# Two transformer layers with gated linear attention, differential attention and gated FFN

A Trainium2 kernel in raw Bass, and a series of changes to it. Each change is traced through the code, then its result is given.

Each of the two layers of a `Fori(0, L)` loop normalizes eight tiles of 128 tokens, projects them, runs gated linear attention and differential attention, and ends with a gated feed-forward part; `out` holds the running activations between the steps. Sync streams weights, gpsimd moves the tiles of `out` and computes reciprocal square roots, and Tensor multiplies operands that are split into a high half (Scalar) and a low half (Vector). In the norm output, `norm_tr` transposes tile `t` into `pair(t % 4)`, which is two PSUM banks; `hT_v` scales and shifts its eight 128-column blocks into the `Fv4` slot `t % 4` of `F`. `hT_hi` then copies the slot to the high half of `hT`, and `hT_lo` writes the difference as the low half. Counting semaphores order the engines: `s_tr`, `s_v`, `s_hh` and `s_hl` count tiles in the norm, and `s_par` counts updates of the parameter columns `kept` and `cur`.

## The inputs

The reference program's inputs, by name, type and shape:

~~~text
x: float32 [1, 1024, 1024]
c: float32 [1, 1024]
w_mod: float32 [2, 1024, 6144]
b_mod: float32 [2, 6144]
norm_gains: float32 [2, 4, 1024]
w_in: float32 [2, 1024, 3088]
w_gla_gate: float32 [2, 16, 256]
b_gla_gate: float32 [2, 256]
gla_norm: float32 [2, 128]
diff_lambda: float32 [2, 4, 64]
diff_norm: float32 [2, 128]
rel_bias: float32 [32, 4]
w_out: float32 [2, 1024, 1024]
w_gate_up: float32 [2, 1024, 5632]
w_down: float32 [2, 2816, 1024]
~~~

## The kernel

This version passes the check below. Parts that the changes do not touch are left out, as marked.

~~~python
import math
import numpy as np
import concourse.bass as bass
from concourse import mybir
from contextlib import ExitStack
F32 = mybir.dt.float32
F32R = mybir.dt.float32r
ACT = mybir.ActivationFunctionType
ALU = mybir.AluOpType
AX = mybir.AxisListType
D = 1024
S = 1024
L = 2
P = 128
KT = D // P
NT = S // P
HALF = 512
LOW = 16
DK = 64
DV = 128
CH = 64
HEADS = 4
FF = -(-8 * D // (3 * 256)) * 256
JT = FF // P
W_IN = 3088
C_GQ, C_GK, C_GV, C_GR, C_GA, C_DQ, C_DV = 0, 256, 512, 1024, 1536, 1552, 2576
EPS = 1e-6
BUCKETS, MAX_DIST = 32, 128
MASKED = -3.0e38
NEAR = 2 * P
N_GA, N_GK0, N_WG, N_GK1, N_GQ0, N_GQ1 = range(6)
N_GV = 6
N_GR = N_GV + 4
N_DQK = N_GR + 4
N_DV = N_DQK + 8
N_OUT = N_DV + 4
N_FF = N_OUT + 2 * KT
N_DOWN = N_FF + 2 * JT
SLOTS = N_DOWN + 2 * JT
MODS = 6 * KT
SLOT = KT * P
assert SLOTS % 2 == 0
P_A, P_B, P_G = 0, 8, 16
P_GN, P_DN, P_LAM, P_BG, NPAR = 48, 49, 50, 51, 53
R_BM, R_GAIN, R_REST, NKEPT = 0, MODS, MODS + 4 * KT, MODS + 4 * KT + 5
MOD1 = 2 * KT
MOD2 = MODS - MOD1
MRING = 4
C_ID, C_MASK, C_LAM = 0, P, 2 * P
NCONST = 2 * P + 2 * L
NROW = 2 * (KT * 4) + 2 * L
def layer_constants():
    c = np.zeros((P, NCONST), np.float32)
    j, q = np.arange(P)[:, None], np.arange(P)[None, :]
    c[:, C_ID:C_ID + P] = j == q
    c[:, C_MASK:C_MASK + P] = (j <= q) & (j // CH == q // CH)
    for l in range(L):
        lam = 0.8 - 0.6 * math.exp(-0.3 * l)
        c[:, C_LAM + 2 * l] = lam
        c[:, C_LAM + 2 * l + 1] = 1.0 - lam
    exact = BUCKETS // 2
    hot = np.zeros((BUCKETS + 1, 3 * P), np.float32)
    for at in range(3 * P - 1):
        d = 2 * P - 1 - at
        n = max(d, 0)
        b = n if n < exact else min(BUCKETS - 1, exact + int(
            np.float32(np.log(np.float32(n) / np.float32(exact)))
            / np.float32(math.log(MAX_DIST / exact)) * np.float32(BUCKETS - exact)))
        hot[b, at] += 1.0
        hot[BUCKETS - 1, at] -= 1.0
        if d < 0:
            hot[BUCKETS, at] = 1.0
    return c, hot
def build(nc, x, c, w_mod, b_mod, gains, w_in, w_gate, b_gate, gla_norm, lam_w, diff_norm,
          rel_bias, w_out, w_gu, w_down, consts, onehot, skew, out):
    ctx = ExitStack()
    with ctx:
        def sb(name, shape, dt=F32):
            return ctx.enter_context(nc.sbuf_tensor(name, shape, dt))
        def sem(name):
            return ctx.enter_context(nc.semaphore(name))
# ... lines 82 to 84 left out
        F = sb("F", [P, JT * S])
        W = sb("W", [P, 5 * 1024])
        cst = sb("cst", [P, NCONST])
        ones = sb("ones", [P, P])
        kept = sb("kept", [P, L, NKEPT])
        cur = sb("cur", [P, NPAR])
        gaT = sb("gaT", [LOW, 2, S], F32R)
        cond = sb("cond", [P, KT])
# ... lines 93 to 95 left out
        ps = ctx.enter_context(nc.psum_tensor("ps", [P, 8, 512], F32))
# ... lines 97 to 99 left out
        Fp, Fat, Fbias = 16384, 20480, 21504
        Fx, Fxn, Fv4, Fj = 0, 8192, 16384, 20480
        gb = W[:, 0:1024]
        xt = [W[:, 1024:2048], W[:, 2048:3072]]
        wt = [W[:, 3072:4096], W[:, 4096:5120]]
        diag = W[:, 4096:5120].rearrange("p (k n) -> p k n", k=KT)
# ... lines 106 to 127 left out
        S_SS, S_MS, S_RS = 0, 24, 48
        S_GSS, S_GMS, S_GRS = 72, 76, 80
        A_NM, A_R, A_RI, A_CO = 0, 16, 32, 48
        s_cst, s_small, s_ones, s_mh = sem("s_cst"), sem("s_small"), sem("s_ones"), sem("s_mh")
        s_xcopy = sem("s_xcopy")
        s_raw = [sem("s_raw0"), sem("s_raw1")]
        s_hi, s_lo = sem("s_hi"), sem("s_lo")
        s_pe = sem("s_pe")
        s_rows, s_cols, s_cond = sem("s_rows"), sem("s_cols"), sem("s_cond")
        s_mf = [sem(f"s_mf{k}") for k in range(KT)]
        s_mfd = sem("s_mfd")
        s_mo = [sem(f"s_mo{r}") for r in range(MRING)]
        s_mn = [sem(f"s_mn{r}") for r in range(2)]
        s_mp, s_ma = sem("s_mp"), sem("s_ma")
        s_mod, s_modv, s_par = sem("s_mod"), sem("s_modv"), sem("s_par")
        s_lp, s_lr, s_le = sem("s_lp"), sem("s_lr"), sem("s_le")
        s_rx, s_rb, s_rbs, s_skew = sem("s_rx"), sem("s_rb"), sem("s_rbs"), sem("s_skew")
        s_cur = sem("s_cur")
        s_bias = sem("s_bias")
        s_xl = [sem(f"s_xl{i}") for i in range(4)]
        s_xr = [sem("s_xr0"), sem("s_xr1")]
        s_n1ss, s_n1ms, s_n1rs = sem("s_n1ss"), sem("s_n1ms"), sem("s_n1rs")
        s_yss, s_yms, s_yrs = sem("s_yss"), sem("s_yms"), sem("s_yrs")
        s_n2ss, s_n2ms, s_n2rs = sem("s_n2ss"), sem("s_n2ms"), sem("s_n2rs")
        s_y, s_yu = sem("s_y"), sem("s_yu")
        s_xs = sem("s_xs")
        s_st = [sem("s_st0"), sem("s_st1")]
        s_xn, s_tr, s_v = sem("s_xn"), sem("s_tr"), sem("s_v")
        s_hh, s_hl = sem("s_hh"), sem("s_hl")
        s_gah, s_gal = sem("s_gah"), sem("s_gal")
        s_zb, s_ab, s_ez, s_ln = sem("s_zb"), sem("s_ab"), sem("s_ez"), sem("s_ln")
        s_lg = sem("s_lg")
        s_tev = sem("s_tev")
        s_nt = sem("s_nt")
        s_gv, s_gr, s_dv = sem("s_gv"), sem("s_gr"), sem("s_dv")
        s_gz = sem("s_gz")
        s_gs0 = sem("s_gs0")
        s_gsc, s_gD, s_gE, s_gC = sem("s_gsc"), sem("s_gD"), sem("s_gE"), sem("s_gC")
        s_gA, s_gd, s_gU, s_gS = sem("s_gA"), sem("s_gd"), sem("s_gU"), sem("s_gS")
        s_gO, s_gsq, s_gss, s_gms = sem("s_gO"), sem("s_gsq"), sem("s_gss"), sem("s_gms")
        s_grs, s_gG, s_gvt = sem("s_grs"), sem("s_gG"), sem("s_gvt")
        s_oT, s_ov = sem("s_oT"), sem("s_ov")
        s_oh, s_ol = sem("s_oh"), sem("s_ol")
        s_qz, s_fin = sem("s_qz"), sem("s_fin")
        s_q, s_qk, s_ba, s_mx = sem("s_q"), sem("s_qk"), sem("s_ba"), sem("s_mx")
        s_ex, s_rc, s_co, s_ad = sem("s_ex"), sem("s_rc"), sem("s_co"), sem("s_ad")
        s_at, s_ate, s_pv = sem("s_at"), sem("s_ate"), sem("s_pv")
        s_asq, s_ams, s_ars, s_on = sem("s_asq"), sem("s_ams"), sem("s_ars"), sem("s_on")
        s_dg, s_gbp, s_gb = sem("s_dg"), sem("s_gbp"), sem("s_gb")
        s_yt = sem("s_yt")
        s_f1, s_f2 = sem("s_f1"), sem("s_f2")
        s_ah, s_al = sem("s_ah"), sem("s_al")
        block = ctx.enter_context(nc.Block())
        CREDIT = 2
        def raw_in(l, n):
            return l * (8 * SLOTS) + 16 * (n // 2 + 1)
        def kn(a):
            return a.rearrange("p (k n) -> p k n", k=KT)
        def tile_of_pairs(base, i, r):
            return F[:, base:base + 2 * S].rearrange("p (a n) -> p a n", a=2)[
                :, :, bass.ds(i * (2 * P) + r * P, P)]
        def head_of_hT(m, h):
            return hT[:, m].rearrange("p k s -> p (k s)")[:, bass.ds(h * S, S)]
        def own_share(m):
            if not 4 <= m < 16:
                return range(0)
            at = (0, 3, 6)[(m - 4) % 3] + (m - 4) // 3 * 8
            return range(at, at + (3, 3, 2)[(m - 4) % 3])
        cond_k = cond[:].unsqueeze(2).to_broadcast([P, KT, P])
        def groups_before(b):
            return b + max(0, b - 4)
        xv = out.rearrange("(t p) d -> p t d", p=P)
        def apart(eng):
            eng.nop(nofuse=True)
        @block.sync
        def _(sp):
            sp.dma_start(cst[:], consts).then_inc(s_cst, 16)
            at = 0
            for src in (gains.rearrange("l i (k p) -> (l i k) p", p=P), gla_norm, diff_norm,
                        b_gate.rearrange("l (k p) -> (l k) p", p=P),
                        c.rearrange("b (k p) -> (b k) p", p=P)):
                n = src.shape[0]
                sp.dma_start(rows_in[at:at + n, 0:P], src).then_inc(s_small, 16)
                at += n
            sp.dma_start(rows_in[0:L * MODS, P:2 * P],
                         b_mod.rearrange("l (k p) -> (l k) p", p=P)).then_inc(s_small, 16)
            sp.dma_start(lam_in,
                         lam_w.rearrange("l i d -> (l i d)")[None, :].to_broadcast([P, L * 4 * DK])
                         ).then_inc(s_small, 16)
            sp.dma_start(rel[0:BUCKETS], rel_bias).then_inc(s_small, 16)
            sp.dma_start(hot[0:BUCKETS + 1], onehot).then_inc(s_small, 16)
            mods = w_mod.rearrange("l (k p) c -> p l k c", p=P)
            for k in range(KT):
                sp.dma_start(mod_first[k], mods[:, 0, k, 0:MOD1 * P]).then_inc(s_mf[k], 16)
            sp.wait_ge(s_rbs, HEADS)
            sp.dma_start(skew.rearrange("h q j -> q h j"),
                         bias_rows.rearrange("p (h j) -> p h j", h=HEADS)
                         ).then_inc(s_skew, 16)
            win = w_in.rearrange("l (k p) c -> p l k c", p=P)
            wo = w_out.rearrange("l (k p) c -> p l k c", p=P)
            wgu = w_gu.rearrange("l (k p) c -> p l k c", p=P)
            wdn = w_down.rearrange("l (k p) c -> p l k c", p=P)
            sp.wait_ge(s_mfd, 1)
            with sp.Fori(0, L) as l:
                def load(g, r, dst, src):
                    sp.wait_ge(s_lo, g + 1)
                    apart(sp)
                    sp.dma_start(dst, src).then_inc(s_raw[r], 16)
                def columns(n, c0, w=P):
                    r = n % 2
                    load(l * SLOTS + n, r,
                         raw[:, r, 0:KT * w].rearrange("p (k n) -> p k n", k=KT),
                         win[:, l, :, bass.ds(c0, w)])
                def own_mods(share):
                    for q in share:
                        if q >= MRING:
                            sp.wait_ge(s_mod, l * MODS + q - MRING + 1)
                            apart(sp)
                        sp.dma_start(kn(own_ring[q % MRING]),
                                     mods[:, l, :, (MOD1 + q) * P:(MOD1 + q + 1) * P]
                                     ).then_inc(s_mo[q % MRING], 16)
                def ring_after(n):
                    return [q + MRING for q in own_share(n - 2) if q + MRING < MOD2]
                columns(N_GA, C_GA, LOW)
                columns(N_GK0, C_GK)
                load(l * SLOTS + N_WG, 0, raw[0:LOW, 0, 0:256], w_gate[l])
                columns(N_GK1, C_GK + P)
                sp.wait_ge(s_xn, l * 16 + 8)
                apart(sp)
                own_mods(range(MRING))
                columns(N_GQ0, C_GQ)
                columns(N_GQ1, C_GQ + P)
                def rows4(n0, c0):
                    for i in range(4):
                        n = n0 + i
                        load(l * SLOTS + n, n % 2,
                             raw[:, n % 2, :].rearrange("p (k n) -> p k n", k=2),
                             win[:, l, 2 * i:2 * i + 2, c0:c0 + 512])
                        own_mods(ring_after(n) if n < N_DQK else [])
                rows4(N_GV, C_GV)
                rows4(N_GR, C_GR)
# ... lines 269 to 275 left out
                for g in range(2):
                    with sp.Fori(0, KT // 2) as i:
                        for r in range(2):
                            load(l * SLOTS + i * 2 + (N_OUT + g * KT + r), r, raw[:, r, :],
                                 wo[:, l, i * 2 + r, :])
                def gate_up(j2, jj):
                    for r in range(2):
                        load(l * SLOTS + j2 * 4 + (N_FF + 2 * jj + r), r, kn(raw[:, r, :]),
                             wgu[:, l, :, bass.ds(j2 * (2 * P) + (jj * P + r * FF), P)])
                with sp.Fori(0, MOD1 // 2) as i:
                    for jj in range(2):
                        gate_up(i, jj)
                        sp.wait_ge(s_n2ss, l * 8 + 8)
                        apart(sp)
                        sp.wait_ge(s_mod, l * MODS + i * 2 + (MOD2 + jj - 1))
                        apart(sp)
                        sp.dma_start(kn(next_ring[jj]),
                                     mods[:, L - 1, :, bass.ds(i * (2 * P) + jj * P, P)]
                                     ).then_inc(s_mn[jj], 16)
                with sp.Fori(MOD1 // 2, JT // 2) as i:
                    for jj in range(2):
                        gate_up(i, jj)
                for g in range(2):
                    with sp.Fori(0, JT // 2) as i:
                        for r in range(2):
                            load(l * SLOTS + i * 2 + (N_DOWN + g * JT + r), r, raw[:, r, :],
                                 wdn[:, l, i * 2 + r, :])
        @block.gpsimd
        def _(pool):
            pool.dma_start(out, x).then_inc(s_xcopy, 16)
            nc.gpsimd.memset(mhalf[:], -0.5).then_inc(s_mh, 1)
            pool.wait_ge(s_mh, 1)
            pool.wait_ge(s_xcopy, 16)
            pool.wait_ge(s_cond, 1)
            def rsqrt(into, frm, w, done):
                nc.gpsimd.tensor_tensor(st[:, into:into + w], st[:, frm:frm + w],
                                        mhalf[:, 0:w], ALU.pow).then_inc(done, 1)
            def mod_product(w):
                nc.gpsimd.tensor_tensor(kn(w), kn(w), cond_k, ALU.mult).then_inc(s_mp, 1)
            def load_x():
                for i in range(4):
                    apart(pool)
                    pool.dma_start(F[:, 2048 * i:2048 * i + 2048].rearrange("p (t d) -> p t d", t=2),
                                   xv[:, 2 * i:2 * i + 2, :]).then_inc(s_xl[i], 16)
            def new_x(l, t):
                pool.wait_ge(s_xs, l * 16 + t + 1)
                apart(pool)
                pool.dma_start(xv[:, t, :], F[:, Fx + D * t:Fx + D * t + D]).then_inc(s_st[t % 2], 16)
                pool.wait_ge(s_n2ms, l * 8 + t + 1)
                rsqrt(S_RS + 16 + t, S_MS + 16 + t, 1, s_n2rs)
            with pool.Fori(0, L) as l:
# ... lines 327 to 360 left out
                for t in range(2):
                    apart(pool)
                    pool.dma_start(xt[t], xv[:, t, :]).then_inc(s_xr[t], 16)
                for t in range(NT):
                    pool.wait_ge(s_yms, l * 16 + 8 + t + 1)
                    rsqrt(S_RS + 8 + t, S_MS + 8 + t, 1, s_yrs)
                    if 1 <= t < NT - 1:
                        r = (t - 1) % 2
                        pool.wait_ge(s_st[r], l * 128 + 64 + 16 * ((t - 1) // 2 + 1))
                        apart(pool)
                        pool.dma_start(xt[r], xv[:, t + 1, :]).then_inc(s_xr[r], 16)
                    pool.wait_ge(s_xs, l * 16 + 8 + t + 1)
                    apart(pool)
                    pool.dma_start(xv[:, t, :], xt[t % 2]).then_inc(s_st[t % 2], 16)
                for r in range(2):
                    pool.wait_ge(s_st[r], l * 128 + 128)
        @block.scalar
        def _(act):
            def hi(l, n, np_=P, w=SLOT):
                r = n % 2
                act.wait_ge(s_raw[r], raw_in(l, n))
                act.wait_ge(s_pe, l * SLOTS + n + 1)
                nc.scalar.activation(wsp[0:np_, r, 0, 0:w], raw[0:np_, r, 0:w],
                                     ACT.Copy).then_inc(s_hi, 1)
            def hi_dyn(l, n0, i):
                r = n0 % 2
                act.wait_ge(s_raw[r], l * (8 * SLOTS) + i * 16 + 16 * (n0 // 2 + 1))
                act.wait_ge(s_pe, l * SLOTS + i * 2 + (n0 + 1))
                nc.scalar.activation(wsp[:, r, 0, :], raw[:, r, :], ACT.Copy).then_inc(s_hi, 1)
            def hi_ff(l, i, q):
                n0 = N_FF + q + 2
                r = n0 % 2
                act.wait_ge(s_raw[r], l * (8 * SLOTS) + i * 32 + 16 * (n0 // 2 + 1))
                act.wait_ge(s_pe, l * SLOTS + i * 4 + (n0 + 1))
                nc.scalar.activation(wsp[:, r, 0, :], raw[:, r, :], ACT.Copy).then_inc(s_hi, 1)
            def pair(r):
                return ps[:, 2 * r:2 * r + 2, :].rearrange("p a b -> p (a b)")
            act.wait_ge(s_cols, 1)
            nc.scalar.activation(cond[:], cols[:, 72:80], ACT.Silu).then_inc(s_cond, 1)
            act.wait_ge(s_lr, 1)
            nc.scalar.activation(ast[:, 4:8], ast[:, 0:4], ACT.Exp).then_inc(s_le, 1)
            with act.Fori(0, L) as l:
                hi(l, 0, P, KT * LOW)
                hi(l, 1)
                for i in range(4):
                    act.wait_ge(s_xl[i], l * 32 + 16)
                    for t in (2 * i, 2 * i + 1):
                        if t:
                            act.wait_ge(s_n1ss, l * 8 + t)
                        nc.scalar.activation(F[:, Fj:Fj + D], F[:, Fx + D * t:Fx + D * t + D],
                                             ACT.Square, accum_out=st[:, S_SS + t:S_SS + t + 1]
                                             ).then_inc(s_n1ss, 1)
                def hT_hi(c0, t):
                    act.wait_ge(s_v, l * 16 + c0 + t + 1)
                    nc.scalar.activation(hT[:, 0, :, t * P:t * P + P],
                                         F[:, Fv4 + D * (t % 4):Fv4 + D * (t % 4) + D]
                                         .rearrange("p (k n) -> p k n", k=KT),
                                         ACT.Copy).then_inc(s_hh, 1)
                for t in range(NT):
                    hT_hi(0, t)
                act.wait_ge(s_pe, l * SLOTS + 1 + CREDIT)
                hi(l, N_WG, LOW, 256)
                nc.scalar.activation(gaT[:, 0, :], pair(0)[0:LOW], ACT.Copy).then_inc(s_gah, 1)
                for n, dst in ((N_GK0, Fgk), (N_WG, None), (N_GK1, Fgk + S), (N_GQ0, Fgq),
                               (N_GQ1, Fgq + S)):
                    act.wait_ge(s_pe, l * SLOTS + n + 1 + CREDIT)
                    hi(l, n + 2)
                    if dst is not None:
                        b = {N_GK0: 1, N_GK1: 0, N_GQ0: 1, N_GQ1: 0}[n]
                        nc.scalar.activation(F[:, dst:dst + S], pair(b), ACT.Copy).then_inc(s_tev, 1)
                act.wait_ge(s_zb, l * 4 + 4)
                nc.scalar.activation(W[:, 0:2048], F[:, Flg:Flg + 2048], ACT.Abs).then_inc(s_ab, 1)
                act.wait_ge(s_ab, l + 1)
                nc.scalar.activation(W[:, 2048:4096], W[:, 0:2048], ACT.Exp, scale=-1.0
                                     ).then_inc(s_ez, 1)
                act.wait_ge(s_ez, l + 1)
                nc.scalar.activation(W[:, 0:2048], W[:, 2048:4096], ACT.Ln, bias=1.0
                                     ).then_inc(s_ln, 1)
                for n in range(N_GV, N_GV + 4):
# ... lines 440 to 442 left out
                for t in range(NT):
                    if t < NT - 1:
                        act.wait_ge(s_nt, l * 21 + 7 + t + 1)
                    else:
                        act.wait_ge(s_pe, l * SLOTS + N_GR + 4 + CREDIT)
                    nc.scalar.activation(F[:, Fg + 512 * t:Fg + 512 * t + 512], ps[:, t, :],
                                         ACT.Silu).then_inc(s_gr, 1)
                def gla_exps(i, r, at):
                    act.wait_ge(s_gD, at + 1)
                    C = tile_of_pairs(Flg, i, r)
                    nc.scalar.activation(We[0].rearrange("p (a n) -> p a n", a=2), C, ACT.Exp,
                                         scale=1.0 / 16.0)
                    nc.scalar.activation(We[1].rearrange("p (a n) -> p a n", a=2), C, ACT.Exp,
                                         scale=-1.0 / 16.0)
                    nc.scalar.activation(We[2], Wd, ACT.Exp, scale=-1.0 / 16.0).then_inc(s_gE, 1)
                def gla_tile(i, r, at, more):
                    act.wait_ge(s_gd, at + 1)
                    nc.scalar.activation(Wvt, F[:, bass.ds(i * 1024 + (Fv + r * 512), 512)],
                                         ACT.Copy).then_inc(s_gvt, 1)
                    hi_dyn(l, N_DQK + r + 2, i)
                    nc.scalar.activation(F[:, bass.ds(i * (2 * S) + (Fq + r * S), S)], pair(r),
                                         ACT.Copy).then_inc(s_tev, 1)
                    if more is not None:
# ... lines 466 to 477 left out
                def oT_hi(h, gain):
                    act.wait_ge(s_oT, l * 8 + h + 1)
                    nc.scalar.activation(hT[:, 0, h, :], pair(3), ACT.Copy,
                                         scale=cur[:, gain:gain + 1]).then_inc(s_oh, 1)
                for h in range(HEADS):
                    oT_hi(h, P_GN)
                with act.Fori(0, HEADS) as h:
# ... lines 485 to 490 left out
                    for m in range(2):
                        rows = slice(DK * m, DK * m + DK)
                        last = nc.scalar.activation(Wq[m][rows], F[rows, bass.ds(h * S + Fq, S)],
                                                    ACT.Copy, scale=DK ** -0.5)
                    last.then_inc(s_q, 1)
                    def exps(u):
                        b, m = u // 2, u % 2
                        n = (b + 1) * P
                        act.wait_ge(s_at, 1 + g0 + (groups_before(b - 1) if b >= 2 else 0))
                        act.wait_ge(s_mx, u0 + u + 1)
                        at = Fp + 2048 * (b % 2) + 1024 * m
# ... lines 502 to 505 left out
                    def probs(b, g):
                        j = groups_before(b) + g
                        w = min(512, (b + 1) * P - 512 * g)
                        act.wait_ge(s_at, 1 + g0 + j + 1)
                        act.wait_ge(s_pv, 1 + b0 + b)
                        nc.scalar.activation(F[:, Fat + 512 * g:Fat + 512 * g + w], ps[:, 6, 0:w],
                                             ACT.Copy).then_inc(s_ate, 1)
                    def outs(b):
                        act.wait_ge(s_pv, 1 + b0 + b + 1)
                        act.wait_ge(s_asq, 1 + b0 + b)
                        nc.scalar.activation(Wj, ps[:, 7, 0:DV], ACT.Square,
                                             accum_out=Wf[0][:, bass.ds(h * NT + b, 1)]
                                             ).then_inc(s_asq, 1)
                        nc.scalar.activation(F[:, bass.ds(h * S + (Fg + b * DV), DV)],
                                             ps[:, 7, 0:DV], ACT.Copy).then_inc(s_on, 1)
# ... lines 521 to 535 left out
                def scratch(ys, xs):
                    act.wait_ge(s_ate, 1 + l * 48 + 48)
                    if ys:
                        act.wait_ge(s_yss, l * 16 + ys)
                    if xs:
                        act.wait_ge(s_n2ss, l * 8 + xs)
                def new_y(j, t, junk):
                    if t % 4 < 3:
                        act.wait_ge(s_y, l * 12 + 3 * (j // 4) + t % 4 + 1)
                    else:
                        end = N_OUT + KT * (j // 4 + 1) if j < 8 else N_DOWN + JT * (j // 4 - 1)
                        act.wait_ge(s_pe, l * SLOTS + end + CREDIT)
                    nc.scalar.activation(junk, pair(t % 4), ACT.Square,
                                         accum_out=st[:, S_SS + 8 + t:S_SS + 9 + t]
                                         ).then_inc(s_yss, 1)
                def new_x(t):
                    act.wait_ge(s_xs, l * 16 + t + 1)
                    nc.scalar.activation(F[:, Fj:Fj + D], F[:, Fx + D * t:Fx + D * t + D],
                                         ACT.Square, accum_out=st[:, S_SS + 16 + t:S_SS + 17 + t]
                                         ).then_inc(s_n2ss, 1)
# ... lines 556 to 570 left out
                with act.Fori(0, JT // 2) as i:
                    for jj in range(2):
# ... lines 573 to 575 left out
                        nc.scalar.activation(W[:, 1024 + 1024 * jj:2048 + 1024 * jj],
                                             pair(2 * jj), ACT.Silu).then_inc(s_f1, 1)
                        hi_ff(l, i, 2 * jj + 1)
                def a_hi(g, k, r, count):
                    act.wait_ge(s_pe, count)
                    nc.scalar.activation(hT[:, 0, r, 0:HALF], F[:, k], ACT.Copy
                                         ).then_inc(s_ah, 1)
# ... lines 583 to 603 left out
        def _(dve):
            v = nc.vector
            def pair(r):
                return ps[:, 2 * r:2 * r + 2, :].rearrange("p a b -> p (a b)")
            def lo(l, n, np_=P, w=SLOT):
                r = n % 2
                dve.wait_ge(s_hi, l * SLOTS + n + 1)
                v.tensor_tensor(wsp[0:np_, r, 1, 0:w], raw[0:np_, r, 0:w],
                                wsp[0:np_, r, 0, 0:w].bitcast(F32), ALU.subtract).then_inc(s_lo, 1)
            def lo_dyn(l, n0, i):
                r = n0 % 2
                dve.wait_ge(s_hi, l * SLOTS + i * 2 + (n0 + 1))
                v.tensor_tensor(wsp[:, r, 1, :], raw[:, r, :], wsp[:, r, 0, :].bitcast(F32),
                                ALU.subtract).then_inc(s_lo, 1)
            def lo_ff(l, i, q):
                n0 = N_FF + q + 2
                r = n0 % 2
                dve.wait_ge(s_hi, l * SLOTS + i * 4 + (n0 + 1))
                v.tensor_tensor(wsp[:, r, 1, :], raw[:, r, :], wsp[:, r, 0, :].bitcast(F32),
                                ALU.subtract).then_inc(s_lo, 1)
# ... lines 624 to 652 left out
            for l in range(L):
# ... lines 654 to 663 left out
                last = v.tensor_copy(kept[:, l, o + P_BG:o + P_BG + 2],
                                     cols[:, 68 + 2 * l:70 + 2 * l])
            last.then_inc(s_par, 1)
            dve.wait_ge(s_par, 1)
            def norm_columns(s, m, gain):
                v.tensor_copy(cur[:, 24 * s + P_B:24 * s + P_B + KT], m[:, 0:KT])
                return v.scalar_tensor_tensor(cur[:, 24 * s + P_A:24 * s + P_A + KT],
                                              m[:, KT:2 * KT], 1.0, gain, ALU.add, ALU.mult)
            dve.wait_ge(s_mfd, 1)
            v.tensor_tensor(Wmod[:, 0:MOD1], ps[:, 0, 0:MOD1], kept[:, 0, R_BM:R_BM + MOD1],
                            ALU.add).then_inc(s_modv, 1)
            dve.wait_ge(s_modv, 1)
            norm_columns(0, Wmod, kept[:, 0, R_GAIN:R_GAIN + KT]).then_inc(s_par, 1)
            dve.wait_ge(s_skew, 16)
            dve.wait_ge(s_par, 2)
            with dve.Fori(0, L) as l:
                v.tensor_copy(cur[:, P_GN:NPAR], kept[:, l, R_REST:NKEPT]).then_inc(s_cur, 1)
                lo(l, 0, P, KT * LOW)
                lo(l, 1)
                dve.wait_ge(s_n1ss, l * 8 + 8)
                v.tensor_scalar(st[:, S_MS:S_MS + 8], st[:, S_SS:S_SS + 8], 1.0 / D, EPS,
                                ALU.mult, ALU.add).then_inc(s_n1ms, 1)
                dve.wait_ge(s_n1rs, l + 1)
                for t in range(NT):
                    v.tensor_scalar(F[:, Fxn + D * t:Fxn + D * t + D], F[:, Fx + D * t:Fx + D * t + D],
                                    st[:, S_RS + t:S_RS + t + 1], None, ALU.mult).then_inc(s_xn, 1)
                dve.wait_ge(s_cur, l + 1)
                def hT_v(c0, t):
                    dve.wait_ge(s_tr, l * 16 + c0 + t + 1)
                    a = P_A + (24 if c0 else 0)
                    for k in range(KT):
                        o = Fv4 + D * (t % 4) + P * k
                        last = v.tensor_scalar(F[:, o:o + P], pair(t % 4)[:, P * k:P * k + P],
                                               cur[:, a + k:a + k + 1], cur[:, a + KT + k:a + KT + k + 1],
                                               ALU.mult, ALU.add)
                    last.then_inc(s_v, 1)
                def hT_lo(c0, t):
                    dve.wait_ge(s_hh, l * 16 + c0 + t + 1)
                    v.tensor_tensor(hT[:, 1, :, t * P:t * P + P],
                                    kn(F[:, Fv4 + D * (t % 4):Fv4 + D * (t % 4) + D]),
                                    hT[:, 0, :, t * P:t * P + P].bitcast(F32),
                                    ALU.subtract).then_inc(s_hl, 1)
                def norm_out(c0):
                    for t in range(NT + 1):
                        if t < NT:
                            hT_v(c0, t)
                        if t:
                            hT_lo(c0, t - 1)
                norm_out(0)
                def lo_sums(m):
                    lo(l, m)
                    for q in own_share(m):
                        dve.wait_ge(s_mp, l * MODS + q + 1)
                        v.tensor_reduce(own_sum[q], own_ring[q % MRING].rearrange(
                            "p (k n) -> p n k", k=KT), AX.X, ALU.add).then_inc(s_mod, 1)
                lo(l, N_WG, LOW, 256)
                dve.wait_ge(s_gah, l + 1)
                v.tensor_tensor(gaT[:, 1, :], pair(0)[0:LOW], gaT[:, 0, :].bitcast(F32),
                                ALU.subtract).then_inc(s_gal, 1)
                lo_sums(N_GK0 + 2)
                lo_sums(N_WG + 2)
                for i in range(4):
                    o = Flg + 512 * i
                    v.tensor_scalar(F[:, o:o + 512], ps[:, 4 + i, :],
                                    cur[:, P_BG + i // 2:P_BG + i // 2 + 1], None,
                                    ALU.add).then_inc(s_zb, 1)
                lo_sums(N_GK1 + 2)
# ... lines 731 to 737 left out
                for t in range(NT):
                    if t < NT - 1:
                        dve.wait_ge(s_nt, l * 21 + t + 1)
                    else:
                        dve.wait_ge(s_pe, l * SLOTS + N_GV + 4 + CREDIT)
                    v.tensor_copy(F[:, Fv + 512 * t:Fv + 512 * t + 512], ps[:, t, :]
# ... lines 744 to 820 left out
                v.tensor_tensor(cur[:, 24 + P_G:24 + P_G + KT], Wmod[:, 3 * KT:4 * KT],
                                gains_l[:, 3 * KT:4 * KT], ALU.mult).then_inc(s_par, 1)
                dve.wait_ge(s_par, l * 2 + 3)
                apart(dve)
                with dve.Fori(0, NT // 2 - 1) as i:
# ... lines 826 to 839 left out
                def oT_lo(h, gain):
                    dve.wait_ge(s_oh, l * 8 + h + 1)
                    v.scalar_tensor_tensor(hT[:, 1, h, :], pair(3), cur[:, gain:gain + 1],
                                           hT[:, 0, h, :].bitcast(F32), ALU.mult,
                                           ALU.subtract).then_inc(s_ol, 1)
# ... lines 845 to 903 left out
                def gate_row(s):
                    for k in range(KT):
                        a = P_G + 24 * s + k
                        last = v.tensor_scalar(diag[:, k, :], ident, cur[:, a:a + 1], None, ALU.mult)
                    last.then_inc(s_dg, 1)
                    dve.wait_ge(s_gbp, l * 2 + s + 1)
                    v.tensor_copy(gb, pair(0)).then_inc(s_gb, 1)
                def y_mean(j, t):
                    dve.wait_ge(s_yss, l * 16 + j + 1)
                    v.tensor_scalar(st[:, S_MS + 8 + t:S_MS + 9 + t], st[:, S_SS + 8 + t:S_SS + 9 + t],
                                    1.0 / D, EPS, ALU.mult, ALU.add).then_inc(s_yms, 1)
                def y_add(j, t, tmp, xtile):
                    dve.wait_ge(s_yrs, l * 16 + j + 1)
                    if j >= 1:
                        dve.wait_ge(s_xs, l * 16 + j)
                    v.scalar_tensor_tensor(tmp, pair(t % 4), st[:, S_RS + 8 + t:S_RS + 9 + t], gb,
                                           ALU.mult, ALU.mult).then_inc(s_yu, 1)
                    dve.wait_ge(s_yu, 1 + l * 16 + j + 1)
                    v.tensor_tensor(xtile, xtile, tmp, ALU.add).then_inc(s_xs, 1)
                def x_norm(t):
                    dve.wait_ge(s_n2ss, l * 8 + t + 1)
                    v.tensor_scalar(st[:, S_MS + 16 + t:S_MS + 17 + t],
                                    st[:, S_SS + 16 + t:S_SS + 17 + t],
                                    1.0 / D, EPS, ALU.mult, ALU.add).then_inc(s_n2ms, 1)
                    dve.wait_ge(s_n2rs, l * 8 + t + 1)
                    v.tensor_scalar(F[:, Fxn + D * t:Fxn + D * t + D], F[:, Fx + D * t:Fx + D * t + D],
                                    st[:, S_RS + 16 + t:S_RS + 17 + t], None, ALU.mult
                                    ).then_inc(s_xn, 1)
                gate_row(0)
                dve.wait_ge(s_gb, l * 2 + 1)
# ... lines 934 to 950 left out
                def gate_up(i, jj):
                    lo_ff(l, i, 2 * jj)
                    lo_ff(l, i, 2 * jj + 1)
                    dve.wait_ge(s_f1, l * JT + i * 2 + (jj + 1))
                    dve.wait_ge(s_pe, l * SLOTS + i * 4 + (N_FF + 2 * jj + 2 + CREDIT))
                    v.tensor_tensor(F[:, bass.ds(i * 2048 + jj * 1024, 1024)],
                                    W[:, 1024 + 1024 * jj:2048 + 1024 * jj], pair(2 * jj + 1),
                                    ALU.mult).then_inc(s_f2, 1)
# ... lines 959 to 973 left out
                dve.wait_ge(s_modv, l * 2 + 3)
                norm_columns(0, Wmod, kept[:, L - 1, R_GAIN:R_GAIN + KT]).then_inc(s_par, 1)
                dve.wait_ge(s_par, l * 2 + 4)
                gate_row(1)
                dve.wait_ge(s_gb, l * 2 + 2)
                def a_lo(src, r, count):
                    dve.wait_ge(s_ah, count)
                    v.tensor_tensor(hT[:, 1, r, 0:HALF], F[:, src], hT[:, 0, r, 0:HALF].bitcast(F32),
                                    ALU.subtract).then_inc(s_al, 1)
                for r in range(2):
                    a_lo(slice(r * S, r * S + HALF), r, l * (2 * JT) + r + 1)
                for g in range(2):
# ... lines 986 to 995 left out
                    for i in range(4):
# ... lines 997 to 999 left out
                        dve.wait_ge(s_xr[t % 2], l * 64 + 16 * (t // 2 + 1))
                        y_add(8 + t, t, wt[0], xt[t % 2])
        @block.tensor
        def _(pe):
            mm = nc.tensor.matmul
            def pair(r):
                return ps[:, 2 * r:2 * r + 2, :].rearrange("p a b -> p (a b)")
            def three(o, a, b, start, stop):
                mm(o, a(0), b(0), start=start, stop=False)
                mm(o, a(0), b(1), start=False, stop=False)
                return mm(o, a(1), b(0), start=False, stop=stop)
            pe.wait_ge(s_cst, 16)
            pe.wait_ge(s_small, 16 * 9)
# ... lines 1013 to 1016 left out
            for h in range(HEADS):
                mm(ps[:, 2 + h, 0:3 * P], hot_bias[0:BUCKETS + 1, P * h:P * h + P],
                   hot[0:BUCKETS + 1], start=True, stop=True).then_inc(s_rb, 1)
            pe.wait_ge(s_cond, 1)
            for k in range(KT):
                pe.wait_ge(s_mf[k], 16)
                for j in range(MOD1):
                    last = mm(ps[:, 0, j:j + 1], mod_first[k][:, j * P:j * P + P],
                              cond[:, k:k + 1],
                              start=(k == 0 and j == 0), stop=(k == KT - 1),
                              skip_group_check=True)
            last.then_inc(s_mfd, 1)
            pe.wait_ge(s_ones, 1)
            pe.wait_ge(s_modv, 1)
            with pe.Fori(0, L) as l:
                def split(n):
                    pe.wait_ge(s_lo, l * SLOTS + n + 1 + CREDIT)
                def norm_tr(c0, t):
                    pe.wait_ge(s_xn, l * 16 + c0 + t + 1)
                    if t >= 4:
                        pe.wait_ge(s_v, l * 16 + c0 + t - 3)
                    elif c0:
                        pe.wait_ge(s_yu, 1 + l * 16 + 4 + t + 1)
                    else:
                        pe.wait_ge(s_yu, 1 + l * 16)
                    for k in range(KT):
                        o = Fxn + D * t + P * k
                        last = nc.tensor.transpose(pair(t % 4)[:, P * k:P * k + P], F[:, o:o + P], ident)
                    last.then_inc(s_tr, 1)
                for t in range(NT):
                    norm_tr(0, t)
                def columns(n_parity, b, halves=(0, 1), w=P, m=P):
                    r = n_parity
                    for hf in halves:
                        for k in range(KT):
                            last = three(pair(b)[0:m, HALF * hf:HALF * hf + HALF],
                                         lambda z: wsp[:, r, z, k * w:k * w + w],
                                         lambda z: hT[:, z, k, HALF * hf:HALF * hf + HALF],
                                         k == 0, k == KT - 1)
                    return last
                pe.wait_ge(s_hl, l * 16 + 8)
                split(N_GA)
                columns(0, 0, w=LOW, m=LOW).then_inc(s_pe, 1)
# ... lines 1060 to 1091 left out
                def free_gv(t):
                    pe.wait_ge(s_tev, l * 12 + 4)
                    pe.wait_ge(s_zb, l * 4 + 4)
# ... lines 1095 to 1148 left out
                def to_features(h, src):
                    if h:
                        pe.wait_ge(s_ol, 1 + l * 8 + h)
                    for t in range(NT):
                        last = nc.tensor.transpose(pair(3)[:, t * P:t * P + P], src(t), ident)
                    last.then_inc(s_oT, 1)
# ... lines 1155 to 1182 left out
                    def weighted(b):
                        pe.wait_ge(s_on, 1 + b0 + b)
                        pe.wait_ge(s_ate, 1 + g0 + groups_before(b + 1))
                        for t in range(b + 1):
                            last = mm(ps[:, 7, 0:DV], F[:, Fat + P * t:Fat + P * t + P],
                                      F[:, bass.ds(h * DV + (Fv + 512 * t), DV)],
                                      start=(t == 0), stop=(t == b))
                        last.then_inc(s_pv, 1)
# ... lines 1191 to 1207 left out
                def gate_row(s):
                    pe.wait_ge(s_dg, l * 2 + s + 1)
                    for k in range(KT):
                        last = mm(pair(0)[:, k * P:k * P + P], ones[:], diag[:, k, :],
                                  start=True, stop=True)
                    last.then_inc(s_gbp, 1)
                    pe.wait_ge(s_gb, l * 2 + s + 1)
# ... lines 1215 to 1230 left out
                    def free(i):
                        if g:
                            pe.wait_ge(s_yu, 1 + l * 16 + i + 1)
# ... lines 1234 to 1238 left out
                for t in range(NT):
                    norm_tr(8, t)
                pe.wait_ge(s_hl, l * 16 + 16)
                apart(pe)
                with pe.Fori(0, JT // 2) as i:
# ... lines 1244 to 1258 left out
                    def free(i):
                        if g:
                            pe.wait_ge(s_yu, 1 + l * 16 + 8 + i + 1)
                    def acts(r):
                        return lambda z, i: hT[:, z, r, i * P:i * P + P]
# ... lines 1264 to 1278 left out
_INS = ["x", "c", "w_mod", "b_mod", "norm_gains", "w_in", "w_gla_gate", "b_gla_gate", "gla_norm",
        "diff_lambda", "diff_norm", "rel_bias", "w_out", "w_gate_up", "w_down"]
def kernel(**inputs):
# ... lines 1282 to 1287 left out
    for name, a in given:
# ... lines 1289 to 1291 left out
        args.append(nc.dram_tensor(f"in_{name}", a.shape, F32, kind="ExternalInput").ap())
    args.append(nc.dram_tensor("bias_rows", (HEADS, P, 3 * P), F32, kind="Internal").ap())
    out = nc.dram_tensor("out_x", (S, D), F32, kind="ExternalOutput").ap()
# ... lines 1295 to 1299 left out
~~~

## The check

Each version is built for the chip and then run in the instruction-level simulator with its race detector on. The run must end, and the outputs must be finite and agree with the reference within bounds. A version can fail by a data race (a PSUM bank conflict among them), a semaphore race, a deadlock, NaN or inf, wrong values, a read of memory that it has not written, or a refusal by the build. The simulator fills memory that was never written with NaN and refuses most reads of bytes that still belong to an earlier tile.

## Change 1, to the kernel above

~~~diff
--- before.py
+++ after.py
@@ -46,6 +46,7 @@
 MOD1 = 2 * KT
 MOD2 = MODS - MOD1
 MRING = 4
+VK = 2
 C_ID, C_MASK, C_LAM = 0, P, 2 * P
 NCONST = 2 * P + 2 * L
 NROW = 2 * (KT * 4) + 2 * L
@@ -152,7 +153,7 @@
         s_y, s_yu = sem("s_y"), sem("s_yu")
         s_xs = sem("s_xs")
         s_st = [sem("s_st0"), sem("s_st1")]
-        s_xn, s_tr, s_v = sem("s_xn"), sem("s_tr"), sem("s_v")
+        s_xn, s_tr, s_v, s_va = sem("s_xn"), sem("s_tr"), sem("s_v"), sem("s_va")
         s_hh, s_hl = sem("s_hh"), sem("s_hl")
         s_gah, s_gal = sem("s_gah"), sem("s_gal")
         s_zb, s_ab, s_ez, s_ln = sem("s_zb"), sem("s_ab"), sem("s_ez"), sem("s_ln")
@@ -411,6 +412,20 @@
                                              ACT.Square, accum_out=st[:, S_SS + t:S_SS + t + 1]
                                              ).then_inc(s_n1ss, 1)
                 def hT_hi(c0, t):
+                    act.wait_ge(s_tr, l * 16 + c0 + t + 1)
+                    if t == 0:
+                        if c0 == 0:
+                            act.wait_ge(s_par, l * 2 + 2)
+                    if t >= 4:
+                        act.wait_ge(s_hl, l * 16 + c0 + t - 3)
+                    a = P_A + (24 if c0 else 0)
+                    for k in range(VK, KT):
+                        o = Fv4 + D * (t % 4) + P * k
+                        last = nc.scalar.activation(F[:, o:o + P], pair(t % 4)[:, P * k:P * k + P],
+                                                    ACT.Identity, scale=cur[:, a + k:a + k + 1],
+                                                    bias=cur[:, a + KT + k:a + KT + k + 1])
+                    last.then_inc(s_va, 1)
+                    act.wait_ge(s_va, l * 16 + c0 + t + 1)
                     act.wait_ge(s_v, l * 16 + c0 + t + 1)
                     nc.scalar.activation(hT[:, 0, :, t * P:t * P + P],
                                          F[:, Fv4 + D * (t % 4):Fv4 + D * (t % 4) + D]
@@ -691,7 +706,7 @@
                 def hT_v(c0, t):
                     dve.wait_ge(s_tr, l * 16 + c0 + t + 1)
                     a = P_A + (24 if c0 else 0)
-                    for k in range(KT):
+                    for k in range(VK):
                         o = Fv4 + D * (t % 4) + P * k
                         last = v.tensor_scalar(F[:, o:o + P], pair(t % 4)[:, P * k:P * k + P],
                                                cur[:, a + k:a + k + 1], cur[:, a + KT + k:a + KT + k + 1],
@@ -1035,6 +1050,7 @@
                     pe.wait_ge(s_xn, l * 16 + c0 + t + 1)
                     if t >= 4:
                         pe.wait_ge(s_v, l * 16 + c0 + t - 3)
+                        pe.wait_ge(s_va, l * 16 + c0 + t - 3)
                     elif c0:
                         pe.wait_ge(s_yu, 1 + l * 16 + 4 + t + 1)
                     else:
~~~

The change divides the eight blocks of the norm output between engines: `hT_v` keeps blocks below `VK = 2` on Vector, and `hT_hi` computes the rest on Scalar under a new semaphore `s_va`. Two things are to be checked: whether Scalar's reads of `cur` come after the writes that `s_par` counts, and whether Vector and Scalar never access one PSUM bank of `pair(t % 4)` at once.

For `c0 == 0`, Scalar reads `cur` columns 2 to 7 and 10 to 15, which `norm_columns(0, ...)` writes. Before the loop `s_par` receives two increments, the second from that call; each layer adds two more, as `dve.wait_ge(s_par, l * 2 + 3)` and `dve.wait_ge(s_par, l * 2 + 4)` show. So `act.wait_ge(s_par, l * 2 + 2)` passes only when this layer's columns are written, and the first place holds for the first norm.

`pair(r)` is banks `2r` and `2r + 1`, each of 512 fp32 columns, and block `k` starts at column `128k`. Blocks 0 to 3 lie in the first bank. With `VK = 2`, `hT_v` reads blocks 0 and 1, while Scalar reads blocks 2 to 7, so blocks 2 and 3 share Vector's bank.

At `t = 0` both engines start on the same `s_tr` count, and Scalar's `s_v` wait stands after its loop. Vector's read of block 1 and Scalar's read of block 2 therefore use bank 0, on all 128 partitions, with no order. The Trainium skill's PSUM page states that two reading engines collide there even at disjoint columns, and that reads then return wrong data.

Verdict: it fails with a data race.

Result: the version failed with a data race.

~~~text
PsumBankConflict: PSUM bank conflict (core 0): Activation READ(ps) and the earlier DVE READ(ps) both use PSUM bank 0, partitions 0-31, and nothing orders them: the earlier instruction is DVE instruction #40 and engine Activation is only synchronized with DVE instructions through #31. Two engines may not access one 2048-byte PSUM bank within the same 32-partition quadrant at the same time, reads included and whether or not their bytes overlap (here partitions 0-127 on DVE and 0-127 on Activation): the bank is one single-ported RAM per partition and the hardware does not arbitrate. On trn2 the NEFF runs to completion and NRT reports TRAINIUM_NC_ERROR_TYPE_PSUM_COLLISION (NRT_EXEC_COMPLETED_WITH_ERR, code 1004), a colliding read can return corrupted data and a colliding Activation or DVE write is mostly dropped; measured for every pairing of a PE write, an Activation read or write and a DVE read or write in one block, clean across quadrants and across banks. Order the two with a semaphore wait, or put them on different banks. (neuron-cc's scheduler fences such pairs, in a pass concourse does not run; Tile serializes the accesses to each PSUM bank.)
[cut]
~~~

## Change 2, to the kernel above

~~~diff
--- before.py
+++ after.py
@@ -46,6 +46,7 @@
 MOD1 = 2 * KT
 MOD2 = MODS - MOD1
 MRING = 4
+VK = 4
 C_ID, C_MASK, C_LAM = 0, P, 2 * P
 NCONST = 2 * P + 2 * L
 NROW = 2 * (KT * 4) + 2 * L
@@ -152,7 +153,7 @@
         s_y, s_yu = sem("s_y"), sem("s_yu")
         s_xs = sem("s_xs")
         s_st = [sem("s_st0"), sem("s_st1")]
-        s_xn, s_tr, s_v = sem("s_xn"), sem("s_tr"), sem("s_v")
+        s_xn, s_tr, s_v, s_va = sem("s_xn"), sem("s_tr"), sem("s_v"), sem("s_va")
         s_hh, s_hl = sem("s_hh"), sem("s_hl")
         s_gah, s_gal = sem("s_gah"), sem("s_gal")
         s_zb, s_ab, s_ez, s_ln = sem("s_zb"), sem("s_ab"), sem("s_ez"), sem("s_ln")
@@ -411,6 +412,20 @@
                                              ACT.Square, accum_out=st[:, S_SS + t:S_SS + t + 1]
                                              ).then_inc(s_n1ss, 1)
                 def hT_hi(c0, t):
+                    act.wait_ge(s_tr, l * 16 + c0 + t + 1)
+                    if t == 0:
+                        if c0 == 0:
+                            act.wait_ge(s_par, l * 2 + 2)
+                    if t >= 4:
+                        act.wait_ge(s_hl, l * 16 + c0 + t - 3)
+                    a = P_A + (24 if c0 else 0)
+                    for k in range(VK, KT):
+                        o = Fv4 + D * (t % 4) + P * k
+                        last = nc.scalar.activation(F[:, o:o + P], pair(t % 4)[:, P * k:P * k + P],
+                                                    ACT.Identity, scale=cur[:, a + k:a + k + 1],
+                                                    bias=cur[:, a + KT + k:a + KT + k + 1])
+                    last.then_inc(s_va, 1)
+                    act.wait_ge(s_va, l * 16 + c0 + t + 1)
                     act.wait_ge(s_v, l * 16 + c0 + t + 1)
                     nc.scalar.activation(hT[:, 0, :, t * P:t * P + P],
                                          F[:, Fv4 + D * (t % 4):Fv4 + D * (t % 4) + D]
@@ -1035,6 +1050,7 @@
                     pe.wait_ge(s_xn, l * 16 + c0 + t + 1)
                     if t >= 4:
                         pe.wait_ge(s_v, l * 16 + c0 + t - 3)
+                        pe.wait_ge(s_va, l * 16 + c0 + t - 3)
                     elif c0:
                         pe.wait_ge(s_yu, 1 + l * 16 + 4 + t + 1)
                     else:
~~~

The change adds a Scalar loop to `hT_hi` that computes blocks `VK = 4` to `KT - 1` of the norm output, counted by `s_va`, and leaves the loop in `hT_v` as printed. Two things are to be checked: whether each block of the `Fv4` slot has one writer or ordered writers, and whether the reads of `pair(t % 4)` by the two engines are kept apart by bank.

`hT_v` still runs `for k in range(KT)`, so Vector writes `F[:, o:o + P]` for blocks 0 to 7. The Scalar loop runs `range(VK, KT)`, blocks 4 to 7, with the same `o = Fv4 + D * (t % 4) + P * k`. Both start behind the same `s_tr` count; Scalar's `s_v` wait comes only after its loop, and `hT_v` does not wait for `s_va`. Blocks 4 to 7 of each slot have two unordered writers.

On the reading side, `pair(t % 4)` is two banks of 512 fp32 columns, and blocks 4 to 7 fill the second. Vector reads both banks and Scalar reads the second. At `t = 0` Scalar's read of block 4 and Vector's reads of blocks 4 to 7 all fall in bank 1, across 128 partitions, with nothing between them.

Scalar's instruction for block 4 carries both faults, and it reads its PSUM input before it writes `F`, so the bank is met first. By the Trainium skill's PSUM page the hardware does not arbitrate such reads and raises a collision error.

Verdict: it fails with a data race.

Result: the version failed with a data race.

~~~text
PsumBankConflict: PSUM bank conflict (core 0): Activation READ(ps) and the earlier DVE READ(ps) both use PSUM bank 1, partitions 0-31, and nothing orders them: the earlier instruction is DVE instruction #46 and engine Activation is only synchronized with DVE instructions through #31. Two engines may not access one 2048-byte PSUM bank within the same 32-partition quadrant at the same time, reads included and whether or not their bytes overlap (here partitions 0-127 on DVE and 0-127 on Activation): the bank is one single-ported RAM per partition and the hardware does not arbitrate. On trn2 the NEFF runs to completion and NRT reports TRAINIUM_NC_ERROR_TYPE_PSUM_COLLISION (NRT_EXEC_COMPLETED_WITH_ERR, code 1004), a colliding read can return corrupted data and a colliding Activation or DVE write is mostly dropped; measured for every pairing of a PE write, an Activation read or write and a DVE read or write in one block, clean across quadrants and across banks. Order the two with a semaphore wait, or put them on different banks. (neuron-cc's scheduler fences such pairs, in a pass concourse does not run; Tile serializes the accesses to each PSUM bank.)
[cut]
~~~

## Change 3, to the kernel above

~~~diff
--- before.py
+++ after.py
@@ -46,6 +46,7 @@
 MOD1 = 2 * KT
 MOD2 = MODS - MOD1
 MRING = 4
+VK = 4
 C_ID, C_MASK, C_LAM = 0, P, 2 * P
 NCONST = 2 * P + 2 * L
 NROW = 2 * (KT * 4) + 2 * L
@@ -152,7 +153,7 @@
         s_y, s_yu = sem("s_y"), sem("s_yu")
         s_xs = sem("s_xs")
         s_st = [sem("s_st0"), sem("s_st1")]
-        s_xn, s_tr, s_v = sem("s_xn"), sem("s_tr"), sem("s_v")
+        s_xn, s_tr, s_v, s_va = sem("s_xn"), sem("s_tr"), sem("s_v"), sem("s_va")
         s_hh, s_hl = sem("s_hh"), sem("s_hl")
         s_gah, s_gal = sem("s_gah"), sem("s_gal")
         s_zb, s_ab, s_ez, s_ln = sem("s_zb"), sem("s_ab"), sem("s_ez"), sem("s_ln")
@@ -411,6 +412,20 @@
                                              ACT.Square, accum_out=st[:, S_SS + t:S_SS + t + 1]
                                              ).then_inc(s_n1ss, 1)
                 def hT_hi(c0, t):
+                    act.wait_ge(s_tr, l * 16 + c0 + t + 1)
+                    if t == 0:
+                        if c0 == 0:
+                            act.wait_ge(s_par, l * 2 + 2)
+                    if t >= 4:
+                        act.wait_ge(s_hl, l * 16 + c0 + t - 3)
+                    a = P_A + (24 if c0 else 0)
+                    for k in range(VK, KT):
+                        o = Fv4 + D * (t % 4) + P * k
+                        last = nc.scalar.activation(F[:, o:o + P], pair(t % 4)[:, P * k:P * k + P],
+                                                    ACT.Identity, scale=cur[:, a + k:a + k + 1],
+                                                    bias=cur[:, a + KT + k:a + KT + k + 1])
+                    last.then_inc(s_va, 1)
+                    act.wait_ge(s_va, l * 16 + c0 + t + 1)
                     act.wait_ge(s_v, l * 16 + c0 + t + 1)
                     nc.scalar.activation(hT[:, 0, :, t * P:t * P + P],
                                          F[:, Fv4 + D * (t % 4):Fv4 + D * (t % 4) + D]
@@ -691,7 +706,7 @@
                 def hT_v(c0, t):
                     dve.wait_ge(s_tr, l * 16 + c0 + t + 1)
                     a = P_A + (24 if c0 else 0)
-                    for k in range(KT):
+                    for k in range(VK):
                         o = Fv4 + D * (t % 4) + P * k
                         last = v.tensor_scalar(F[:, o:o + P], pair(t % 4)[:, P * k:P * k + P],
                                                cur[:, a + k:a + k + 1], cur[:, a + KT + k:a + KT + k + 1],
~~~

The change gives blocks below `VK = 4` of the norm output to `hT_v` and the others to a Scalar loop in `hT_hi` that increments `s_va`; `norm_tr` is not edited. Two things are to be checked: whether Scalar overwrites an `Fv4` slot only after `hT_lo` has read it, and whether `norm_tr` transposes into `pair(t % 4)` only after Scalar has read the earlier tile.

A slot of `Fv4` is used again four tiles later. From `t = 4`, Scalar waits `act.wait_ge(s_hl, l * 16 + c0 + t - 3)`, and `hT_lo(c0, t - 4)`, whose subtraction reads the slot, is the instruction that brings `s_hl` to that count. The slot is safe.

For PSUM, take `c0 = 0` and tile 0 in `pair(0)`. Vector reads blocks 0 to 3 in bank 0 and raises `s_v` to `l * 16 + 1`. Scalar reads blocks 4 to 7 in bank 1 and raises `s_va`. `norm_tr(0, 4)` writes all eight blocks of `pair(0)` after two waits: `s_xn`, which Vector raised for all tiles before `hT_v` began, and `s_v` at `l * 16 + 1`.

Vector issues `hT_v(0, 0)` ahead of `hT_lo(0, 0)`, its first wait on `s_hh`, so that `s_v` count says nothing of Scalar's loop. Tensor can write block 4 of tile 4 into bank 1 while Scalar still reads tile 0 there: the bank collides, and Scalar can pick up the wrong tile.

Verdict: it fails with a data race.

Result: the version failed with a data race.

~~~text
PsumBankConflict: PSUM bank conflict (core 0): PE WRITE(ps) and the earlier Activation READ(ps) both use PSUM bank 1, partitions 0-31, and nothing orders them: the earlier instruction is Activation instruction #16 and engine PE is only synchronized with Activation instructions through #12. Two engines may not access one 2048-byte PSUM bank within the same 32-partition quadrant at the same time, reads included and whether or not their bytes overlap (here partitions 0-127 on Activation and 0-127 on PE): the bank is one single-ported RAM per partition and the hardware does not arbitrate. On trn2 the NEFF runs to completion and NRT reports TRAINIUM_NC_ERROR_TYPE_PSUM_COLLISION (NRT_EXEC_COMPLETED_WITH_ERR, code 1004), a colliding read can return corrupted data and a colliding Activation or DVE write is mostly dropped; measured for every pairing of a PE write, an Activation read or write and a DVE read or write in one block, clean across quadrants and across banks. Order the two with a semaphore wait, or put them on different banks. (neuron-cc's scheduler fences such pairs, in a pass concourse does not run; Tile serializes the accesses to each PSUM bank.)
[cut]
~~~

## Change 4, to the kernel above

~~~diff
--- before.py
+++ after.py
@@ -194,6 +194,8 @@
             at = (0, 3, 6)[(m - 4) % 3] + (m - 4) // 3 * 8
             return range(at, at + (3, 3, 2)[(m - 4) % 3])
         cond_k = cond[:].unsqueeze(2).to_broadcast([P, KT, P])
+        def new_tile(t):
+            return xt[t % 2] if t < 4 else F[:, Fx + D * t:Fx + D * t + D]
         def groups_before(b):
             return b + max(0, b - 4)
         xv = out.rearrange("(t p) d -> p t d", p=P)
@@ -219,6 +221,9 @@
             mods = w_mod.rearrange("l (k p) c -> p l k c", p=P)
             for k in range(KT):
                 sp.dma_start(mod_first[k], mods[:, 0, k, 0:MOD1 * P]).then_inc(s_mf[k], 16)
+            for k in range(KT):
+                sp.wait_ge(s_mf[k], 16)
+            sp.dma_start(out, x).then_inc(s_xcopy, 16)
             sp.wait_ge(s_rbs, HEADS)
             sp.dma_start(skew.rearrange("h q j -> q h j"),
                          bias_rows.rearrange("p (h j) -> p h j", h=HEADS)
~~~

The change defines a helper `new_tile` and has the sync engine, after the `s_mf` waits, copy `x` to `out` with an increment of `s_xcopy`. Two things are to be checked: whether this copy is ordered against gpsimd's own copy and every later access of `out`, and whether `pool.wait_ge(s_xcopy, 16)` still proves that the data it guards has landed.

Gpsimd begins with `pool.dma_start(out, x).then_inc(s_xcopy, 16)`. The new line issues the same 4 MiB copy from sync, behind eight `s_mf` waits that concern only sync's own weight loads of 1 MiB each; ahead of the copy sync waits on nothing else. `load_x` on gpsimd reads `xv`, a view of `out`, and raises `s_xl[i]`, which Scalar needs in layer 0.

The waits allow this order: gpsimd's copy lands, `s_xcopy` reaches 16, `s_cond` is set, and the load reads `out`; sync then passes `s_mf` and writes `out`. The Trainium skill's DMA page gives only a waited completion semaphore as an order between DMAs, and sync waited on no `s_xl`. Write and read race.

The two copies are unordered as well, but in this sequence the load is the later access that sync's write meets. The count suffers too: `s_xcopy` gets 32 from two DMAs, engine by engine, so 16 can be parts of both. The load may then read rows that neither has landed, which harms a chip although both carry the same bytes.

Verdict: it fails with a data race.

Result: the version failed with a data race.

~~~text
RaceCondition: Single-core race (core 0)
WRITE(out_x) without proper synchronization with prior op READ(out_x) that updates s_xl0 to 16, but this WRITE only waited on s_xl0 >= 0. Both are SDMA packets (numbered per (queue, engine) ring, over the whole run, in the order their producers registered them): prior is packets on SWDGE queue 0 (qPoolDynamic) engines 0,1,2,3,4,5,6,7,8,9,10,11,12,13,14,15 (#1 on engine 0); current is packets on HWDGE queue of SP (qSPDynamicHW) engines 0,1,2,3,4,5,6,7,8,9,10,11,12,13,14,15 (#18 on engine 0): different DMA queues, and nothing but a waited semaphore orders packets across queues. Remedy: wait the  [cut]
[cut]
~~~

## Change 5, to the kernel above

This one passes the check and is taken as given; later changes start from it.

~~~diff
--- before.py
+++ after.py
@@ -46,6 +46,7 @@
 MOD1 = 2 * KT
 MOD2 = MODS - MOD1
 MRING = 4
+VK = 4
 C_ID, C_MASK, C_LAM = 0, P, 2 * P
 NCONST = 2 * P + 2 * L
 NROW = 2 * (KT * 4) + 2 * L
@@ -152,7 +153,7 @@
         s_y, s_yu = sem("s_y"), sem("s_yu")
         s_xs = sem("s_xs")
         s_st = [sem("s_st0"), sem("s_st1")]
-        s_xn, s_tr, s_v = sem("s_xn"), sem("s_tr"), sem("s_v")
+        s_xn, s_tr, s_v, s_va = sem("s_xn"), sem("s_tr"), sem("s_v"), sem("s_va")
         s_hh, s_hl = sem("s_hh"), sem("s_hl")
         s_gah, s_gal = sem("s_gah"), sem("s_gal")
         s_zb, s_ab, s_ez, s_ln = sem("s_zb"), sem("s_ab"), sem("s_ez"), sem("s_ln")
~~~

## Change 6, on top of change 5

~~~diff
--- before.py
+++ after.py
@@ -412,6 +412,20 @@
                                              ACT.Square, accum_out=st[:, S_SS + t:S_SS + t + 1]
                                              ).then_inc(s_n1ss, 1)
                 def hT_hi(c0, t):
+                    act.wait_ge(s_tr, l * 16 + c0 + t + 1)
+                    if t == 0:
+                        if c0 == 0:
+                            act.wait_ge(s_par, l * 2 + 2)
+                    if t >= 4:
+                        act.wait_ge(s_hl, l * 16 + c0 + t - 3)
+                    a = P_A + (24 if c0 else 0)
+                    for k in range(VK, KT):
+                        o = Fv4 + D * (t % 4) + P * k
+                        last = nc.scalar.activation(F[:, o:o + P], pair(t % 4)[:, P * k:P * k + P],
+                                                    ACT.Identity, scale=cur[:, a + k:a + k + 1],
+                                                    bias=cur[:, a + KT + k:a + KT + k + 1])
+                    last.then_inc(s_va, 1)
+                    act.wait_ge(s_va, l * 16 + c0 + t + 1)
                     act.wait_ge(s_v, l * 16 + c0 + t + 1)
                     nc.scalar.activation(hT[:, 0, :, t * P:t * P + P],
                                          F[:, Fv4 + D * (t % 4):Fv4 + D * (t % 4) + D]
@@ -692,7 +706,7 @@
                 def hT_v(c0, t):
                     dve.wait_ge(s_tr, l * 16 + c0 + t + 1)
                     a = P_A + (24 if c0 else 0)
-                    for k in range(KT):
+                    for k in range(VK):
                         o = Fv4 + D * (t % 4) + P * k
                         last = v.tensor_scalar(F[:, o:o + P], pair(t % 4)[:, P * k:P * k + P],
                                                cur[:, a + k:a + k + 1], cur[:, a + KT + k:a + KT + k + 1],
@@ -1036,6 +1050,7 @@
                     pe.wait_ge(s_xn, l * 16 + c0 + t + 1)
                     if t >= 4:
                         pe.wait_ge(s_v, l * 16 + c0 + t - 3)
+                        pe.wait_ge(s_va, l * 16 + c0 + t - 3)
                     elif c0:
                         pe.wait_ge(s_yu, 1 + l * 16 + 4 + t + 1)
                     else:
~~~

The change limits `hT_v` to blocks below `VK`, computes the remaining blocks on Scalar inside `hT_hi`, and makes `norm_tr` wait for `s_va` as well as `s_v`. Two things are to be checked: whether the split at `VK = 4` puts the two engines' reads of `pair(t % 4)` in different PSUM banks, and whether `cur` is complete for both values of `c0` before Scalar reads it.

`pair(r)` is two banks of 512 fp32 columns, with block `k` at column `128k`. With `VK = 4`, `hT_v` reads blocks 0 to 3, all in bank `2r`, and Scalar reads blocks 4 to 7, all in bank `2r + 1`. Tensor returns four tiles later, after `s_v` and `s_va` each reach `l * 16 + c0 + t - 3`, one count per tile; after tile 7 it waits for `s_hl`. No bank has two engines at once.

For `c0 = 0`, `s_par` holds `l * 2 + 2` once `norm_columns(0, ...)` for this layer is done: two increments before the loop, two per layer. For `c0 = 8`, `s_tr` follows `s_xn` from `x_norm`, which Vector, a strict FIFO, issues behind `dve.wait_ge(s_par, l * 2 + 3)`. Scalar reads `cur` after the writes in front of that wait, behind which the `hT_v` of the passing kernel reads the same columns.

In the `Fv4` slot the engines write disjoint halves, and the copy to `hT` waits for `s_va` and `s_v`. From `t = 4`, Scalar overwrites a slot only after `hT_lo` of tile `t - 4` has raised `s_hl`.

Verdict: it passes the check.

Result: the version passed the check.
